# A change to a kernel

A Trainium2 kernel in Tile. Each change is traced through the code before it is run; then its result is given, and at the end why.

## The inputs

From the reference program:

~~~python
D_MODEL = 1024
BATCH = 1
SEQ = 256
DEPTH = 2
N_EVEN = (DEPTH + 1) // 2
N_ODD = DEPTH // 2
D_FF = 2816
RMS_EPS = 1e-6
ROPE_THETA = 10000.0
GLA_HEADS = 4
GLA_DK = 64
GLA_DV = 128
GLA_GATE_RANK = 16
GLA_GATE_TAU = 16.0
GLA_CHUNK = 64
POOL_WINDOWS = (2, 4, 8, 16)
POOL_GROUPS = 4
POOL_GROUP_DIM = 128
POOL_DIM = POOL_GROUPS * POOL_GROUP_DIM
ATT_HEADS = 8
ATT_KV_HEADS = 2
ATT_HEAD_DIM = 128
IDX_HEADS = 4
IDX_DIM = 64
TOPK_MAX = 256
Q_BLOCK = 128
EVEN_SIZES = (GLA_HEADS * GLA_DK, GLA_HEADS * GLA_DK, GLA_HEADS * GLA_DV, GLA_HEADS * GLA_DV, GLA_GATE_RANK, POOL_DIM)
EVEN_IN = sum(EVEN_SIZES)
EVEN_SPLITS = tuple(int(s) for s in np.cumsum(EVEN_SIZES)[:-1])
EVEN_MIX = GLA_HEADS * GLA_DV + POOL_DIM
ODD_SIZES = (ATT_HEADS * ATT_HEAD_DIM, ATT_KV_HEADS * ATT_HEAD_DIM, ATT_KV_HEADS * ATT_HEAD_DIM, IDX_HEADS * IDX_DIM, IDX_DIM, IDX_HEADS)
ODD_IN = sum(ODD_SIZES)
ODD_SPLITS = tuple(int(s) for s in np.cumsum(ODD_SIZES)[:-1])
DEPTH_2 = 1
def setup_inputs(seed=0):
    out = dict(first_inputs(seed))
    for name, value in second_inputs(seed + 1).items():
        if name != "x":
            out[name + "_2"] = value
    return out
def setup_inputs(seed=0):
    import zlib
    import numpy as np
    out = dict(_drawn_inputs(seed))
    spreads = {}
    factors = {'ffn2_norm': 3.265,
     'gla_out_norm': 3.535,
     'pool_scale': 2.679,
     'ffn1_norm_2': 6.562,
     'mix_norm_2': 8.0,
     'mla_q_lat_norm_2': 8.0,
     'mla_kv_lat_norm_2': 8.0,
     'mla_q_nope_gain_2': 8.0,
     'mla_q_rope_gain_2': 8.0,
     'mla_k_nope_gain_2': 8.0,
     'mla_k_rope_gain_2': 8.0,
     'fox_q_gain_2': 8.0,
     'fox_k_gain_2': 8.0,
     'b_gate_2': 37.188,
     'ffn2_norm_2': 7.416}
    for name, (base, spread) in spreads.items():
        noise = np.random.default_rng([zlib.crc32(name.encode()), seed]).standard_normal(out[name].shape)
        drawn = base * np.exp(spread * noise) if base else spread * noise
        out[name] = __import__('jax').numpy.asarray(drawn.astype(out[name].dtype))
    for name, factor in factors.items():
        out[name] = (out[name] * factor).astype(out[name].dtype)
    return out
~~~

## The kernel

This version passes the check below. Parts that the changes do not touch are left out, as marked.

~~~python
from contextlib import ExitStack
import numpy as np
import concourse.bass as bass
import concourse.tile as tile
from concourse import mybir
from concourse._compat import with_exitstack
F32 = mybir.dt.float32
F32R = mybir.dt.float32r
I32 = mybir.dt.int32
AF = mybir.ActivationFunctionType
ALU = mybir.AluOpType
AX = mybir.AxisListType
PSUM = bass.MemoryType.PSUM
P = 128
D = 1024
KD = 8
NT = 2
NFU = 22
PAIRS = (0, 1, 10)
HALF = 512
EPS = 1e-6
PIECE = 512
NEG = -1e30
TAKEN = -3e38
BEHIND = {("m2", "gate"): 1, ("m0", "o"): 3, ("m1", "o"): 2}
ALL_STAGES = ("f0", "m0", "f1", "f2", "m1", "f3", "f4", "m2", "f5")
GAIN_ROW = {s: i for i, s in enumerate(ALL_STAGES)}
FINAL_ROW = 9
LEVELS = (128, 64, 32, 16, 8, 4)
EV_U = 388
EV_COLS = 4 * EV_U
IDX_A = 324
MLA_A = 360
WINDOWS = (2, 4, 8, 16)
C_IDENT, C_TRI, C_CAUS, C_INV = 0, 128, 256, 512
C_COLS = 592
M_BAND, M_LEVEL, M_BASE = 0, 1536, 1920
M_COLS = 2048
E_POOLW, E_GB, E_PS = 0, 512, 514
R_ROWS = (192, 128, 32, 32, 8)
# ... lines 41 to 85 left out
def macaron_kernel(ctx, tc, stages, x, wstream, gains, consts, mconsts, pos, e_small, e_gw, e_on,
# ... lines 87 to 91 left out
    V = nc.vector
# ... lines 93 to 97 left out
    cst = ctx.enter_context(tc.tile_pool(name="cst", bufs=1))
    rawp = ctx.enter_context(tc.tile_pool(name="raw", bufs=3))
    wp = ctx.enter_context(tc.tile_pool(name="w", bufs=4))
    xtp = ctx.enter_context(tc.tile_pool(name="xt", bufs=2))
    gp = ctx.enter_context(tc.tile_pool(name="gain", bufs=1))
    tmp = ctx.enter_context(tc.tile_pool(name="tmp", bufs=2))
    psA = ctx.enter_context(tc.tile_pool(name="psA", bufs=4, space=PSUM))
    psG = ctx.enter_context(tc.tile_pool(name="psG", bufs=2, space=PSUM))
    psT = ctx.enter_context(tc.tile_pool(name="psT", bufs=2, space=PSUM))
    uid = [0]
    def T(pool, cols, tag, dt=F32, parts=P, bufs=None):
        uid[0] += 1
        shape = [parts] + (list(cols) if isinstance(cols, (list, tuple)) else [cols])
        kw = {} if bufs is None else {"bufs": bufs}
        return pool.tile(shape, dt, tag=tag, name=f"{tag}_{uid[0]}", **kw)
    def bank(pool):
        return T(pool, HALF, {id(psA): "acc", id(psG): "g", id(psT): "t"}[id(pool)])
# ... lines 115 to 131 left out
    def front():
        want = {mybir.EngineType.Activation, mybir.EngineType.DVE}
        found = []
        for i in reversed(nc.cur_bb.bb.instructions):
            if i.engine in want:
                want.discard(i.engine)
                found.append(i)
                if not want:
                    break
        return found
    def split_block(key, off, n, step, hi, lo, pool):
        src = wstream[off:off + P * n].rearrange("(p n) -> p n", p=P)
        for s in range(2):
            raw = T(pool, 1024, "raw", bufs=4) if pool else T(rawp, 1024, "raw")
            nc.sync.dma_start(raw[:, :step], src[:, s * step:(s + 1) * step])
            for c0 in range(0, step, PIECE):
                c1 = min(step, c0 + PIECE)
                sl = slice(s * step + c0, s * step + c1)
                last["hi"] = nc.scalar.copy(hi[:, sl], raw[:, c0:c1])
                last["lo"] = V.tensor_tensor(lo[:, sl], raw[:, c0:c1], hi[:, sl].bitcast(F32), op=ALU.subtract)
    def W3(key, k, n):
        hi, lo = W(key)
        return (hi[:, :k * n].rearrange("p (k n) -> p k n", n=n),
                lo[:, :k * n].rearrange("p (k n) -> p k n", n=n))
    def mm3(o_, ah, al, bh, bl, first, last):
        mm(o_, lhsT=ah, rhs=bh, start=first, stop=False)
        mm(o_, lhsT=ah, rhs=bl, start=False, stop=False)
        mm(o_, lhsT=al, rhs=bh, start=False, stop=last)
    def split_to(hi, lo, src):
        last["split"] = nc.scalar.copy(hi, src)
        V.tensor_tensor(lo, src, hi.bitcast(F32), op=ALU.subtract)
    last = {}
    def tsl(t):
        return slice(t * P, (t + 1) * P)
# ... lines 166 to 172 left out
    def load_gain(row, pool=None, tag="gain"):
        g = T(pool or gp, D, tag)
        nc.scalar.dma_start(g, gains[row].partition_broadcast(P))
        return g
    def rsqrt_of(ms, n, tag):
        rs = T(tmp, n, tag)
        nc.gpsimd.tensor_tensor(rs, ms, nhalf[:, :n], op=ALU.pow)
        return rs
    def inv_rms(t):
        ss = T(tmp, 2, "ss")
        for s in range(2):
            sq = T(tmp, HALF, "sq", bufs=1)
            act(sq, h[t][:, s * HALF:(s + 1) * HALF], AF.Square, scale=1.0 / 32.0,
                accum_out=ss[:, s:s + 1])
        ms = T(tmp, 1, "ms")
        V.scalar_tensor_tensor(ms, ss[:, 0:1], EPS, ss[:, 1:2], op0=ALU.add, op1=ALU.add)
        return rsqrt_of(ms, 1, "rs")
    def transpose_split(src, hi, lo, n):
        pt = bank(psT)
        for k in range(n):
            pe_t(pt[:, k * P:(k + 1) * P], src[:, k * P:(k + 1) * P], ident)
        split_to(hi, lo, pt[:, :n * P].rearrange("p (k n) -> p k n", n=P))
    def norm_to(t, gain, xt):
        rs = inv_rms(t)
        xns = []
        for s in range(2):
            sl = slice(s * HALF, (s + 1) * HALF)
            xns.append(T(tmp, HALF, "xn"))
            last["xn"] = V.scalar_tensor_tensor(xns[s], h[t][:, sl], rs, gain[:, sl], op0=ALU.mult, op1=ALU.mult)
        return Turns([lambda s=s: to_xt(xns[s], xt, t, s) for s in range(2)])
    def to_xt(xn, xt, t, s):
        transpose_split(xn, xt[0][:, 4 * s:4 * s + 4, tsl(t)], xt[1][:, 4 * s:4 * s + 4, tsl(t)], 4)
    def new_xt():
        both = T(xtp, [KD, 2, NT * P], "xt", F32R)
        return both[:, :, 0], both[:, :, 1], both.rearrange("p k a n -> p k (a n)")
    nexts, late, tail = {}, [], []
    class Turns:
        def __init__(self, parts):
            self.parts = list(parts)
        def one(self):
            if self.parts:
                self.parts.pop(0)()
        def __call__(self):
            while self.parts:
                self.one()
    def finish():
        if tail:
            tail.pop()()
    def finish_at(*at):
        turns = tail.pop() if tail else None
        return lambda k: turns.one() if turns and k in at else None
    def prepare(si):
        if si < len(stages):
            st = stages[si]
            nexts[si] = {"gain": load_gain(GAIN_ROW[st]), "xt": None}
    def xt_of(si):
        if nexts[si]["xt"] is None:
            nexts[si]["xt"] = new_xt()
        return nexts[si]["xt"]
    def after(si, t, acc, scale):
        nxt = si + 1
        final = nxt < len(stages) and nexts[nxt].get("final")
        if final:
            xg = []
            s1 = T(tmp, 2, "ss")
            s2 = T(tmp, 2, "ss2")
        if nxt == len(stages):
            q = 256
            for n in range(4):
                sl = slice(n * q, (n + 1) * q)
                V.scalar_tensor_tensor(h[t][:, sl], acc[n // 2][:, (n % 2) * q:(n % 2 + 1) * q], scale or 1.0, h[t][:, sl],
                                       op0=ALU.mult, op1=ALU.add)
                nc.sync.dma_start(out[tsl(t), sl], h[t][:, sl])
            return lambda: None
        for n in range(2):
            sl = slice(n * HALF, (n + 1) * HALF)
            if scale is None:
                V.tensor_tensor(h[t][:, sl], acc[n], h[t][:, sl], op=ALU.add)
            else:
                V.scalar_tensor_tensor(h[t][:, sl], acc[n], scale, h[t][:, sl], op0=ALU.mult, op1=ALU.add)
            if final:
                xn = T(tmp, HALF, "xn")
                V.tensor_tensor(xn, h[t][:, sl], final[:, sl], op=ALU.mult)
                for d, z in ((s1, h[t][:, sl]), (s2, xn)):
                    sq = T(tmp, HALF, "sq", bufs=1)
                    act(sq, z, AF.Square, scale=1.0 / 32.0, accum_out=d[:, n:n + 1])
                xg.append(xn)
        if final:
            ms = T(tmp, 2, "ms2")
            V.scalar_tensor_tensor(ms[:, 0:1], s1[:, 0:1], EPS, s1[:, 1:2], op0=ALU.add, op1=ALU.add)
            V.tensor_tensor(ms[:, 1:2], s2[:, 0:1], s2[:, 1:2], op=ALU.add)
            V.scalar_tensor_tensor(ms[:, 1:2], ms[:, 0:1], EPS, ms[:, 1:2], op0=ALU.mult, op1=ALU.add)
            rs = rsqrt_of(ms, 2, "rs2")
            for n in range(2):
                sl = slice(n * HALF, (n + 1) * HALF)
                V.scalar_tensor_tensor(xg[n], xg[n], rs[:, 1:2], nexts[nxt]["gain"][:, sl],
                                       op0=ALU.mult, op1=ALU.mult)
            def settle():
                act(h[t], h[t], AF.Copy, scale=rs[:, 0:1])
                nc.gpsimd.tensor_tensor(h[t], h[t], final, op=ALU.mult)
            late.append(settle)
            return Turns([lambda n=n: to_xt(xg[n], xt_of(nxt), t, n) for n in range(2)])
        elif nxt < len(stages):
            return norm_to(t, nexts[nxt]["gain"], xt_of(nxt))
        return lambda: None
    def proj(dst, key, n, xt, t, hook=None):
        for kh in range(2):
            wh, wl = W3(key + (kh,), 4, n)
            for k in range(4):
                kk = 4 * kh + k
                if hook:
                    hook(kk)
                mm3(dst, xt[0][:, kk, tsl(t)], xt[1][:, kk, tsl(t)], wh[:, k], wl[:, k], kk == 0, kk == 7)
    def out_proj(acc, xt, t, stage, js, first, last, hook=None):
        for j in js:
            wh, wl = W3((stage, "o", j), 2, D)
            for k in range(2):
                kk = 2 * j + k
                a, b = xt[0][:, kk, tsl(t)], xt[1][:, kk, tsl(t)]
                if hook:
                    hook(j, k)
                for n in range(2):
                    sl = slice(n * HALF, (n + 1) * HALF)
                    mm3(acc[n], a, b, wh[:, k, sl], wl[:, k, sl],
                        first and j == js[0] and k == 0, last and j == js[-1] and k == 1)
    def bc(ap, axis, shape):
        return ap.unsqueeze(axis).to_broadcast(shape)
    def start(pool):
        grow = T(pool, D, "grow", bufs=1)
        one = T(pool, P, "one", bufs=1)
        nc.gpsimd.memset(grow[:P - 1], 0.0)
        nc.vector.memset(one, 1.0)
        half = [slice(s * HALF, (s + 1) * HALF) for s in range(2)]
        nc.scalar.dma_start(grow[P - 1:P], gains[0:1])
        nc.scalar.dma_start(ident, consts[:, C_IDENT:C_IDENT + P])
# ... lines 308 to 315 left out
        def stir(n):
            for _ in range(n):
                keep(mm(spare, lhsT=idle[:, :P], rhs=idle, start=True, stop=True))
# ... lines 319 to 323 left out
        for kh in range(2):
            key = (stages[0], "gp", 0, kh)
            src = wstream[offs[key][0]:offs[key][0] + P * 2048].rearrange("(p n) -> p n", p=P)
            marks.append(front())
            wcache[key] = [T(wp, 2048, n, F32R) for n in ("hi", "lo")]
            for s in range(2):
                raw = T(pool, 1024, "raw", bufs=4) if kh else T(rawp, 1024, "raw")
                step = 1024 if kh else PIECE
                for c in range(0, 1024, step):
                    nc.sync.dma_start(raw[:, c:c + step], src[:, s * 1024 + c:s * 1024 + c + step])
                for c in range(2):
                    raws[kh, 2 * s + c] = raw[:, c * PIECE:(c + 1) * PIECE]
        def w_hi(kh, i):
            hi = wcache[stages[0], "gp", 0, kh][0]
            keep(nc.scalar.copy(hi[:, i * PIECE:(i + 1) * PIECE], raws[kh, i]))
        def w_lo(kh, i, eng=V):
            hi, lo = [z[:, i * PIECE:(i + 1) * PIECE] for z in wcache[stages[0], "gp", 0, kh]]
            keep(eng.tensor_tensor(lo, raws[kh, i], hi.bitcast(F32), op=ALU.subtract))
        def x_n(t, s):
            xn[t, s] = T(pool, HALF, "xns", bufs=4)
            keep(V.scalar_tensor_tensor(xn[t, s], h[t][:, half[s]], rs[t], gb[s], op0=ALU.mult, op1=ALU.mult))
        def x_tr(t, s):
            pt[t, s] = bank(psT)
            for k in range(4):
                keep(pe_t(pt[t, s][:, tsl(k)], xn[t, s][:, tsl(k)], ident))
        def x_part(t, s):
            to = [z[:, 4 * s:4 * s + 4, tsl(t)] for z in xt_of(0)[:2]]
            return to, pt[t, s].rearrange("p (k n) -> p k n", n=P)
        def x_hi(t, s):
            (hi, lo), src_ = x_part(t, s)
            keep(nc.scalar.copy(hi, src_))
        def x_lo(t, s):
            (hi, lo), src_ = x_part(t, s)
            keep(V.tensor_tensor(lo, src_, hi.bitcast(F32), op=ALU.subtract))
        def x_rs(t):
            ss = T(tmp, 2, "ss")
            keep(act(T(tmp, HALF, "sq", bufs=1), h[t][:, half[0]], AF.Square, scale=1.0 / 32.0,
                     accum_out=ss[:, 0:1]))
            keep(V.tensor_tensor_reduce(out=T(pool, HALF, "sqv"), in0=h[t][:, half[1]], in1=h[t][:, half[1]],
                                        scale=1.0 / D, scalar=0.0, op0=ALU.mult, op1=ALU.add,
                                        accum_out=ss[:, 1:2]))
            ms = T(tmp, 1, "ms")
            keep(V.scalar_tensor_tensor(ms, ss[:, 0:1], EPS, ss[:, 1:2], op0=ALU.add, op1=ALU.add))
            rs.append(rsqrt_of(ms, 1, "rs"))
# ... lines 368 to 378 left out
        x_tr(0, 1)
        w_lo(0, 1, nc.gpsimd)
        w_hi(0, 2)
        w_hi(0, 3)
        w_lo(0, 2)
        w_lo(0, 3, nc.gpsimd)
        x_tr(1, 0)
        x_hi(1, 0)
# ... lines 387 to 403 left out
    def ffn(si):
# ... lines 405 to 408 left out
        fp = ctx2.enter_context(tc.tile_pool(name=f"ffn{si}", bufs=2, reuse_waits="tile"))
# ... lines 410 to 412 left out
        def glu(ps_g, ps_u, n):
            th = T(fp, 256, "th")
            act(th[:, :n], ps_g, AF.Tanh, scale=0.5)
            sg = T(fp, 256, "sg")
            V.scalar_tensor_tensor(sg[:, :n], th[:, :n], 1.0, ps_g, op0=ALU.add, op1=ALU.mult)
            hu = T(fp, 256, "hu", bufs=3)
            V.scalar_tensor_tensor(hu[:, :n], sg[:, :n], 0.5, ps_u, op0=ALU.mult, op1=ALU.mult)
            return hu
        def hid(p):
            if p not in hh:
                hh[p] = [T(fp, [2, NT * P], f"hid{a}", F32R, bufs=3) for a in "hl"]
            return hh[p]
# ... lines 425 to 442 left out
        def g_tr(p, t):
            hu = pend.pop((p, t))
            pt = bank(psT)
            for m in range(2):
                pe_t(pt[:, tsl(m)], hu[:, tsl(m)], ident)
            hi, lo = hid(p)
            split_to(hi[:, :, tsl(t)], lo[:, :, tsl(t)], pt[:, :256].rearrange("p (m n) -> p m n", n=P))
# ... lines 450 to 465 left out
        def down(u, t, half=(0, 1)):
            if t not in acc:
                acc[t] = [bank(psA) for _ in range(2)]
            wh, wl = W3((st, "d", u // 2), 2, D)
            a, b = [z[:, u % 2, tsl(t)] for z in hh[u // 2]]
            for n in half:
                sl = slice(n * HALF, (n + 1) * HALF)
                mm3(acc[t][n], a, b, wh[:, u % 2, sl], wl[:, u % 2, sl], cnt[t, n] == 0, cnt[t, n] == NFU - 1)
                cnt[t, n] += 1
        if si == 0:
# ... lines 476 to 500 left out
            with ExitStack() as order:
                for m in front():
                    order.enter_context(tc.issue_after(m))
                prepare(1)
        else:
            seq = ((0, 0), (1, 0), (0, 1), (1, 1))
            for i, pt_ in enumerate(seq):
                g_as(*pt_, finish_at(2, 5) if i == 1 else lambda k: None)
                if i:
                    g_tr(*seq[i - 1])
# ... lines 511 to 531 left out
        down(a - 1, 0)
        g_as(c, 1, lambda k: g_tr(c, 0) if k == 2 else None, (0,))
        if si + 1 == len(stages):
            g_as(c, 1, parts=(1,))
            down(a, 0)
# ... lines 537 to 542 left out
                    down(u, 1, (n,))
            after(si, 1, acc[1], 0.5)
            return
        down(a, 0)
        down(b, 0)
        fin = after(si, 0, acc[0], 0.5)
        g_as(c, 1, parts=(1,))
        down(a - 2, 1)
        down(a - 1, 1)
        g_tr(c, 1)
        fin()
        down(a, 1)
        down(b, 1)
        tail.append(after(si, 1, acc[1], 0.5))
    def mixer_gla(si):
        st = stages[si]
        xt = xt_of(si)
        prepare(si + 1)
        sp = ctx2.enter_context(tc.tile_pool(name="gla", bufs=1, reuse_waits="tile"))
        mc = T(sp, M_COLS, "mc")
        nc.scalar.dma_start(mc, mconsts)
        es = T(sp, E_PS + 4, "es")
        nc.scalar.dma_start(es, e_small)
        gw = T(sp, 256, "gw", parts=16)
        nc.scalar.dma_start(gw, e_gw)
        on = T(sp, HALF, "on")
        nc.scalar.dma_start(on, e_on.partition_broadcast(P))
        pj = [T(sp, EV_COLS, f"pj{t}") for t in range(NT)]
        uu = [p[:, 16:16 + HALF] for p in pj]
        vv = [p[:, 528:528 + HALF] for p in pj]
        gg = [p[:, 1040:1040 + HALF] for p in pj]
        def unit(u, t, hook=None):
            ps = bank(psG)
            proj(ps[:, :EV_U], (st, "p", u), EV_U, xt, t, hook)
            dst = pj[t][:, u * EV_U:(u + 1) * EV_U]
            nc.scalar.copy(dst, ps[:, :EV_U])
        qk = [T(sp, HALF, f"qk{j}") for j in range(2)]
        def qk_unit(j):
            wh, wl = W3((st, "qk", j), 8, 256)
            ps = bank(psG)
            for m in range(2):
                for k in range(KD):
                    mm3(ps[:, m * 256:(m + 1) * 256], wh[:, k, tsl(m)], wl[:, k, tsl(m)],
                        xt[0][:, k], xt[1][:, k], k == 0, k == 7)
            act(qk[j], ps, AF.Copy, scale=(0.125, 1.0)[j])
        unit(0, 0, finish_at(6, 7))
        unit(0, 1)
        pt = bank(psT)
        for t in range(NT):
            pe_t(pt[:16, tsl(t)], pj[t][:, :16], ident)
        aT = T(sp, 256, "aT", parts=16)
        V.tensor_copy(aT, pt[:16, :256])
        zp = bank(psT)
        for m in range(2):
            mm(zp[:, m * 256:(m + 1) * 256], lhsT=gw[:, tsl(m)], rhs=aT, start=True, stop=True)
        az = T(sp, HALF, "az")
        mn = T(sp, HALF, "mn")
        for m in range(2):
            sl = slice(m * 256, (m + 1) * 256)
            gb = es[:, E_GB + m:E_GB + m + 1]
            act(az[:, sl], zp[:, sl], AF.Abs, bias=gb)
            V.tensor_scalar(mn[:, sl], zp[:, sl], gb, 0.0, op0=ALU.add, op1=ALU.min)
        act(az, az, AF.Exp, scale=-1.0)
        act(az, az, AF.Ln, bias=1.0)
        V.tensor_tensor(mn, mn, az, op=ALU.subtract)
        ones = T(sp, P, "ones")
        nc.gpsimd.memset(ones, 1.0)
        bb = T(sp, HALF, "bb")
        for c in range(4):
            V.tensor_tensor_scan(bb[:, tsl(c)], ones, mn[:, tsl(c)], 0.0, op0=ALU.mult, op1=ALU.add)
        unit(1, 0)
        qk_unit(0)
        qk_unit(1)
        S = T(sp, 2 * HALF, "S")
        nc.gpsimd.memset(S, 0.0)
        S8 = S.rearrange("p (e i) -> p e i", i=P)
        qb = []
        for i in range(3):
            qb.append(T(sp, HALF, f"qb{i + 1}"))
            nc.gpsimd.memset(qb[i], 0.0)
        def base_level():
            b4 = bb.rearrange("p (n c) -> p n c", c=2)
            d2 = T(sp, 256, "d2")
            V.tensor_tensor(d2, b4[:, :, 1], b4[:, :, 0], op=ALU.subtract)
            V.tensor_scalar(d2, d2, -960.0, None, op0=ALU.max)
            e2 = T(sp, HALF, "az")
            act(e2[:, :256], d2, AF.Exp, scale=1.0 / 16.0)
            act(e2[:, 256:], d2, AF.Exp, scale=-1.0 / 16.0)
            kd0 = T(sp, HALF, "kd", bufs=3)
            o2 = kd0.rearrange("p (n c) -> p n c", c=2)
            s2 = qk[1].rearrange("p (n c) -> p n c", c=2)
            nc.gpsimd.tensor_copy(o2[:, :, 0], s2[:, :, 0])
            V.tensor_tensor(o2[:, :, 1], s2[:, :, 1], e2[:, 256:], op=ALU.mult)
            qb0 = T(sp, 2 * HALF, "qb0")
            nc.gpsimd.memset(qb0, 0.0)
            for par in range(2):
                r = slice(par * 64, par * 64 + 64)
                dst = qb0.rearrange("p (c e n d) -> p c e n d", c=4, e=2, d=2)[r, :, par]
                src = qk[0].rearrange("p (c n d) -> p c n d", c=4, d=2)[r]
                nc.gpsimd.tensor_copy(dst[:, :, :, 0], src[:, :, :, 0])
                V.tensor_tensor(dst[:, :, :, 1], src[:, :, :, 1],
                                e2[:, :256].rearrange("p (c n) -> p c n", c=4)[r], op=ALU.mult)
            for t in range(NT):
                ps = bank(psA)
                for m in range(2):
                    c = m * NT + t
                    mm(ps[:, m * 256:(m + 1) * 256], lhsT=kd0[:, tsl(c)], rhs=qb0[:, c * 256:(c + 1) * 256],
                       start=True, stop=True)
                V.copy_predicated(S8[:, 4 * t:4 * t + 4], bc(mc[:, M_BASE:M_BASE + P].bitcast(I32), 1, [P, 4, P]),
                                  ps.rearrange("p (e i) -> p e i", i=P))
        levels = {}
        def prepare_level(li):
            L = LEVELS[li]
            hf = L // 2
            nb = HALF // L
            bl = bb.rearrange("p (n c s) -> p n c s", c=2, s=hf)
            ref = bl[:, :, 0, hf - 1:hf].to_broadcast([P, nb, hf])
            dd = T(sp, HALF, "dd", bufs=3)
            dv = dd.rearrange("p (n c s) -> p n c s", c=2, s=hf)
            nc.gpsimd.tensor_tensor(dv[:, :, 0], ref, bl[:, :, 0], op=ALU.subtract)
            nc.gpsimd.tensor_tensor(dv[:, :, 1], bl[:, :, 1], ref, op=ALU.subtract)
            act(dd, dd, AF.Exp, scale=1.0 / 16.0)
            kd = T(sp, HALF, "kd", bufs=3)
            nc.gpsimd.tensor_tensor(kd, qk[1], dd, op=ALU.mult)
            qd = qb[li % 3]
            n1 = P // L
            for par in range(2):
                r = slice(par * 64, par * 64 + 64)
                V.tensor_tensor(
                    qd.rearrange("p (c e n s) -> p c e n s", c=4, e=2, s=hf)[r, :, par],
                    qk[0].rearrange("p (c n d s) -> p c n d s", c=4, n=n1, d=2)[r, :, :, 1],
                    dd.rearrange("p (c n d s) -> p c n d s", c=4, n=n1, d=2)[r, :, :, 1], op=ALU.mult)
            levels[li] = (kd, qd, hf)
        def level(li):
            kd, qd, hf = levels.pop(li)
            ps = bank(psA)
            for t in range(NT):
                for m in range(2):
                    c = m * NT + t
                    mm(ps[:, (t * 2 + m) * P:(t * 2 + m + 1) * P], lhsT=kd[:, tsl(c)], rhs=qd[:, tsl(c)],
                       start=True, stop=True)
            msk = mc[:, M_LEVEL + 64 * li:M_LEVEL + 64 * (li + 1)].bitcast(I32)
            V.copy_predicated(
                S8.rearrange("p e (n c s) -> p e n c s", c=2, s=hf)[:, :, :, 1],
                bc(msk, 1, [P, 8, 64]).rearrange("p e (n s) -> p e n s", s=hf),
                ps.rearrange("p (e n s) -> p e n s", e=8, s=hf))
        mix = new_xt()
        pTs = [T(sp, HALF, "mn"), T(sp, HALF, "pT")]
        def pool_window(g2):
            ps = bank(psG)
            for gi in range(2):
                g = 2 * g2 + gi
                bands = [mc[:, M_BAND + (3 * g + i) * P:M_BAND + (3 * g + i + 1) * P] for i in range(3)]
                base = gi * 256
                mm(ps[:, base:base + P], lhsT=uu[0][:, tsl(g)], rhs=bands[0], start=True, stop=True)
                mm(ps[:, base + P:base + 256], lhsT=uu[1][:, tsl(g)], rhs=bands[1], start=True, stop=False)
                mm(ps[:, base + P:base + 256], lhsT=uu[0][:, tsl(g)], rhs=bands[2], start=False, stop=True)
            nc.scalar.copy(pTs[g2], ps)
        def pool_mix(g2):
            ps = bank(psG)
            for gi in range(2):
                g = 2 * g2 + gi
                mm(ps[:, gi * 256:(gi + 1) * 256], lhsT=es[:, E_POOLW + g * P:E_POOLW + (g + 1) * P],
                   rhs=pTs[g2][:, gi * 256:(gi + 1) * 256], start=True, stop=True)
            for gi in range(2):
                g = 2 * g2 + gi
                src = ps[:, gi * 256:(gi + 1) * 256]
                sc = es[:, E_PS + g:E_PS + g + 1]
                act(mix[0][:, 4 + g], src, AF.Copy, scale=sc)
                V.scalar_tensor_tensor(mix[1][:, 4 + g], src, sc, mix[0][:, 4 + g].bitcast(F32),
                                       op0=ALU.mult, op1=ALU.subtract)
        unit(1, 1)
        base_level()
        prepare_level(0)
        prepare_level(1)
        unit(2, 0)
        level(0)
        prepare_level(2)
        level(1)
        prepare_level(3)
        unit(2, 1)
        level(2)
        pool_window(0)
        prepare_level(4)
        level(3)
        unit(3, 0)
        prepare_level(5)
        level(4)
        pool_window(1)
        pool_mix(0)
        level(5)
        unit(3, 1)
        gn = []
        for t in range(NT):
            th = T(sp, HALF, "gth")
            act(th, gg[t], AF.Tanh, scale=0.5)
            V.scalar_tensor_tensor(th, th, 1.0, gg[t], op0=ALU.add, op1=ALU.mult)
            V.scalar_tensor_tensor(gg[t], th, 0.5, on, op0=ALU.mult, op1=ALU.mult)
            gn.append(gg[t])
        def gla_out(t):
            ps = bank(psG)
            for m in range(2):
                if t:
                    ml = slice(m * 256, (m + 1) * 256)
                    mm(ps[:, ml], lhsT=qe[:, tsl(m)], rhs=S1[:, ml], start=True, stop=False)
                for hd in (2 * m, 2 * m + 1):
                    mm(ps[:, tsl(hd)], lhsT=S8[:, 4 * t + hd], rhs=vv[t][:, tsl(hd)], start=t == 0,
                       stop=t == 0 or hd % 2 == 1)
            sq = T(sp, HALF, "gth")
            act(sq, ps, AF.Square, scale=P ** -0.5)
            ss = T(sp, 4, "gss", bufs=2)
            V.tensor_reduce(ss, sq.rearrange("p (e d) -> p e d", d=P), axis=AX.X, op=ALU.add)
            V.tensor_scalar(ss, ss, EPS, None, op0=ALU.add)
            rs = rsqrt_of(ss, 4, "grs")
            y = T(sp, HALF, "gy", bufs=2)
            for hd in range(4):
                V.scalar_tensor_tensor(y[:, tsl(hd)], ps[:, tsl(hd)], rs[:, hd:hd + 1], gn[t][:, tsl(hd)],
                                       op0=ALU.mult, op1=ALU.mult)
            return lambda: transpose_split(y, mix[0][:, 0:4, tsl(t)], mix[1][:, 0:4, tsl(t)], 4)
        pool_mix(1)
        fin0 = gla_out(0)
        b3 = bb.rearrange("p (m t i) -> p m t i", m=2, t=NT)
        q3 = qk[0].rearrange("p (m t i) -> p m t i", m=2, t=NT)
        k3 = qk[1].rearrange("p (m t i) -> p m t i", m=2, t=NT)
        kd1 = T(sp, 256, "kd1")
        kd1v = kd1.rearrange("p (m i) -> p m i", m=2)
        V.tensor_tensor(kd1v, b3[:, :, 0, P - 1:P].to_broadcast([P, 2, P]), b3[:, :, 0], op=ALU.subtract)
        act(kd1, kd1, AF.Exp, scale=1.0 / 16.0)
        V.tensor_tensor(kd1v, kd1v, k3[:, :, 0], op=ALU.mult)
        pt = bank(psT)
        for m in range(2):
            pe_t(pt[:, tsl(m)], kd1[:, tsl(m)], ident)
        kdT = T(sp, 256, "kdT")
        nc.scalar.copy(kdT, pt[:, :256])
        sps = bank(psT)
        S1 = T(sp, HALF, "S1")
        nc.gpsimd.memset(S1, 0.0)
        for m in range(2):
            ml = slice(m * 256, (m + 1) * 256)
            mm(sps[:, ml], lhsT=kdT[:, tsl(m)], rhs=vv[0][:, ml], start=True, stop=True)
        for par in range(2):
            r = slice(par * 64, par * 64 + 64)
            nc.scalar.copy(S1.rearrange("p (m e d) -> p m e d", m=2, e=2)[r, :, par],
                           sps.rearrange("p (m e d) -> p m e d", m=2, e=2)[r, :, par])
        qe = T(sp, 256, "qe")
        qev = qe.rearrange("p (m i) -> p m i", m=2)
        act(qev, b3[:, :, 1], AF.Exp, scale=1.0 / 16.0)
        V.tensor_tensor(qev, qev, q3[:, :, 1], op=ALU.mult)
        fin1 = gla_out(1)
        acc = [[bank(psA) for _ in range(2)] for _ in range(NT)]
        out_proj(acc[0], mix, 0, st, (2, 3), True, False)
        fin0()
        out_proj(acc[1], mix, 1, st, (2, 3), True, False)
        fin1()
        out_proj(acc[0], mix, 0, st, (0, 1), False, True)
        fin = after(si, 0, acc[0], None)
        out_proj(acc[1], mix, 1, st, (0, 1), False, True, lambda j, k: fin.one() if (j, k) == (1, 1) else None)
        fin()
        tail.append(after(si, 1, acc[1], None))
    rot = {}
    def rotary_tables():
        pi = T(cst, 4, "posi", I32)
        nc.scalar.dma_start(pi, pos)
        pf = T(cst, 4, "posf")
        V.tensor_copy(pf, pi)
        n = 2 * 64 + 2 * 16
        tabs = T(cst, [2, n], "tabs")
        magic = 12582912.0
        i2pi = 0.15915494309189535
        c1, c2, c3 = 6.28125, 0.0019350051879882812, 3.019916050561733e-07
        half_pi = 1.5707963267948966
        with tc.tile_pool(name="rot", bufs=1, reuse_waits="tile") as rp:
            ang = T(rp, n, "ang")
            for s in range(2):
                w, i0, base = ((64, 0, 0), (16, 64, 128))[s]
                for t in range(NT):
                    V.tensor_scalar(ang[:, base + t * w:base + (t + 1) * w], cc[:, C_INV + i0:C_INV + i0 + w],
                                    pf[:, 2 * s + t:2 * s + t + 1], None, op0=ALU.mult)
            for j in range(2):
                kk = T(rp, n, f"kk{j}")
                if j == 0:
                    V.tensor_scalar(kk, ang, i2pi, 0.25, op0=ALU.mult, op1=ALU.add)
                    V.tensor_scalar(kk, kk, magic, None, op0=ALU.add)
                else:
                    V.tensor_scalar(kk, ang, i2pi, magic, op0=ALU.mult, op1=ALU.add)
                V.tensor_scalar(kk, kk, magic, None, op0=ALU.subtract)
                rr = T(rp, n, f"rr{j}")
                V.scalar_tensor_tensor(rr, kk, -c1, ang, op0=ALU.mult, op1=ALU.add)
                V.scalar_tensor_tensor(rr, kk, -c2, rr, op0=ALU.mult, op1=ALU.add)
                V.scalar_tensor_tensor(rr, kk, -c3, rr, op0=ALU.mult, op1=ALU.add)
                if j == 0:
                    V.tensor_scalar(rr, rr, half_pi, None, op0=ALU.add)
                V.tensor_scalar(rr, rr, 3.1415925, -3.1415925, op0=ALU.min, op1=ALU.max)
                act(tabs[:, j], rr, AF.Sin)
        for t in range(NT):
            rot["att", t] = [tabs[:, j, t * 64:(t + 1) * 64] for j in range(2)]
            rot["idx", t] = [tabs[:, j, t * 64:(t + 1) * 64:2] for j in range(2)]
            rot["mla", t] = [tabs[:, j, 128 + t * 16:128 + (t + 1) * 16] for j in range(2)]
    def rope(pool, dst, src, heads, hw, tabs, tag, bufs=1, eng=None):
        eng = eng or V
        shape = [P, heads, 2, hw]
        n = heads * 2 * hw
        both = T(pool, 2 * n, tag, bufs=bufs)
        xcv, xsv = [both[:, j * n:(j + 1) * n].rearrange("p (e c f) -> p e c f", c=2, f=hw) for j in range(2)]
        for tab, z in zip(tabs, (xcv, xsv)):
            tb = tab.unsqueeze(1).unsqueeze(1) if len(tab.shape) == 2 else tab.unsqueeze(1)
            eng.tensor_tensor(z, src, tb.to_broadcast(shape), op=ALU.mult)
        eng.tensor_tensor(dst[:, :, 0], xcv[:, :, 0], xsv[:, :, 1], op=ALU.subtract)
        eng.tensor_tensor(dst[:, :, 1], xcv[:, :, 1], xsv[:, :, 0], op=ALU.add)
    def masked_softmax(pool, ps, mask, n, w, scale, ssum, bufs):
        sm = T(pool, HALF, "sm", bufs=bufs)
        mx = T(pool, 8, "mx", bufs=bufs)
        heads = [sm[:, i * w:(i + 1) * w] for i in range(n)]
        for i, z in enumerate(heads):
            V.tensor_tensor_reduce(out=z, in0=ps[:, i * w:(i + 1) * w], in1=mask, scale=1.0, scalar=TAKEN,
                                   op0=ALU.add, op1=ALU.max, accum_out=mx[:, i:i + 1])
        V.tensor_scalar(mx[:, 4:4 + n], mx[:, :n], -scale, None, op0=ALU.mult)
        for i, z in enumerate(heads):
            act(z, z, AF.Exp, scale=scale, bias=mx[:, 4 + i:5 + i], accum_out=ssum[:, i:i + 1])
        return sm, heads
    def mixer_dsa(si):
# ... lines 864 to 866 left out
        sp = ctx2.enter_context(tc.tile_pool(name="dsa", bufs=1, reuse_waits="tile"))
# ... lines 868 to 882 left out
            def fin():
                pt = bank(psT)
                for m in range(3):
                    pe_t(pt[:, tsl(m)], r[:, tsl(m)], ident)
                nc.scalar.copy(qiT[t], pt[:, :256])
                nc.scalar.copy(kiT[:, tsl(t)], pt[:, 256:384])
# ... lines 889 to 896 left out
            def fin():
                pt = bank(psT)
                for m in range(2):
                    pe_t(pt[:, tsl(m)], r[:, tsl(m)], ident)
                nc.scalar.copy(kT[:, :, tsl(t)], pt[:, :256].rearrange("p (g n) -> p g n", n=P))
            return fin
        def unit_q(u, t):
# ... lines 904 to 907 left out
            nc.scalar.copy(r, ps)
            rope(sp, rv, rv, 4, 64, rot["att", t], "rqp", eng=nc.gpsimd)
            def fin():
                pt = bank(psT)
                for m in range(4):
                    pe_t(pt[:, tsl(m)], r[:, tsl(m)], ident)
                nc.scalar.copy(qT[t][:, 4 * u:4 * u + 4], pt.rearrange("p (g n) -> p g n", n=P))
            return fin
        def select(t):
# ... lines 917 to 919 left out
            for m in range(2):
                for par in range(2):
                    r = slice(par * 64, par * 64 + 64)
                    mm(both[par][:, m * w:(m + 1) * w], lhsT=qiT[t][r, tsl(m)], rhs=kiT[r, :w], start=True, stop=True)
            for par in range(2):
                act(rl[:, par * HALF:par * HALF + 2 * w], both[par][:, :2 * w], AF.Relu)
            isc = [T(sp, 256, f"isc{t}{i}") for i in range(2)]
            cur = caus[t]
# ... lines 928 to 933 left out
            def rounds(lo, hi):
                for r in range(lo, hi):
                    m = m8[:, 8 * r:8 * r + 8]
                    V.max(out=m, in_=cur)
                    V.match_replace(out=cur, in_to_replace=m, in_values=cur, imm_value=TAKEN)
                if hi == 8:
                    V.tensor_scalar(bias[t], cur, -2e38, NEG, op0=ALU.is_gt, op1=ALU.mult)
                    V.tensor_tensor(bias[t], bias[t], caus[t], op=ALU.add)
# ... lines 942 to 944 left out
        def scores(t, g):
# ... lines 946 to 949 left out
            for b0 in range(0, 4, n):
                ps = bank(psG if t and g else psA)
                for i in range(n):
                    mm(ps[:, i * w:(i + 1) * w], lhsT=qT[t][:, 4 * g + b0 + i], rhs=kT[:, g, :w],
# ... lines 954 to 960 left out
        def values(t, g):
            pts = []
            for s in range(t + 1):
# ... lines 964 to 967 left out
                if s:
                    V.tensor_copy(pT, pt)
                else:
                    nc.scalar.copy(pT, pt)
                pts.append(pT)
# ... lines 973 to 977 left out
        fa0 = unit_a(0)
        fk0 = unit_kv(0, finish_at(5, 6))
        fa0()
        fa1 = unit_a(1)
# ... lines 982 to 1016 left out
    def mixer_mla(si):
# ... lines 1018 to 1020 left out
        sp = ctx2.enter_context(tc.tile_pool(name="mla", bufs=1, reuse_waits="tile"))
# ... lines 1022 to 1025 left out
        gcol = T(sp, 2, "gcol")
        nc.gpsimd.memset(gcol, 1.0)
        for j in range(2):
            V.tensor_tensor(gcol[0:64, j:j + 1], col[:, 2 * j:2 * j + 1], col[:, 2 * j + 1:2 * j + 2], op=ALU.mult)
        bg = T(sp, 16, "bg")
        nc.scalar.dma_start(bg, r_bg)
        V.tensor_scalar(bg, bg, 0.5, None, op0=ALU.mult)
        ones = T(sp, P, "ones")
        nc.gpsimd.memset(ones, 1.0)
        pa = [T(sp, MLA_A, f"pa{t}") for t in range(NT)]
        lf = T(sp, 32, "lf")
        def unit_a(t):
            ps = bank(psG)
            proj(ps[:, :MLA_A], (st, "a", 0), MLA_A, xt, t)
            nc.scalar.copy(pa[t], ps[:, :MLA_A])
            V.tensor_tensor(lf[:, 8 * t:8 * t + 8], ps[:, 352:360], row[:, 384:392], op=ALU.add)
        rowv = {"q": (0, 192), "kv": (192, 320), "kr": (320, 352)}
        lat, krot = {}, {}
        def latents(t):
            ss = T(sp, 3, "ss3", bufs=2)
            for i, (a, b) in enumerate(rowv.values()):
                sq = T(sp, 192, "sq3", bufs=1)
                act(sq[:, :b - a], pa[t][:, a:b], AF.Square, scale=(b - a) ** -0.5, accum_out=ss[:, i:i + 1])
            V.tensor_scalar(ss, ss, EPS, None, op0=ALU.add)
            rs = rsqrt_of(ss, 3, "rs3")
            for i, (a, b) in enumerate(rowv.values()):
                V.scalar_tensor_tensor(pa[t][:, a:b], pa[t][:, a:b], rs[:, i:i + 1], row[:, a:b],
                                       op0=ALU.mult, op1=ALU.mult)
# ... lines 1054 to 1057 left out
        def latents_t(t):
            pt = bank(psT)
            for i, (a, b) in enumerate(((0, P), (P, 192), (192, 320))):
                pe_t(pt[:b - a, tsl(i)], pa[t][:, a:b], ident)
            lh = T(sp, 3 * P, "lath", F32R)
            ll = T(sp, 3 * P, "latl", F32R)
            split_to(lh[:, :P], ll[:, :P], pt[:, :P])
            split_to(lh[:64, P:2 * P], ll[:64, P:2 * P], pt[:64, P:2 * P])
            split_to(lh[:, 2 * P:], ll[:, 2 * P:], pt[:, 2 * P:3 * P])
            lat[t] = (lh, ll)
        qT = {t: T(sp, [8, P], "qT", bufs=2) for t in range(NT)}
        kT = T(sp, [8, 256], "kT")
        vt = [T(sp, HALF, "vt", bufs=4) for _ in range(NT)]
        def to_channels(src, w, dst, scale):
            for g in range(2):
                pt = bank(psT)
                for e in range(4):
                    pe_t(pt[:w, tsl(e)], src[:, 4 * g + e, :w], ident)
                sv = pt[:w].rearrange("p (e n) -> p e n", n=P)
                if scale is None:
                    V.tensor_copy(dst[:w, 4 * g:4 * g + 4], sv)
                else:
                    act(dst[:w, 4 * g:4 * g + 4], sv, AF.Copy, scale=scale)
        qtabs = {}
        for t in range(NT):
# ... lines 1083 to 1088 left out
        def mla_q(t):
# ... lines 1090 to 1093 left out
            for c0, nh in ((0, 5), (5, 3)):
                ps = bank(psA)[:, :nh * 96]
                sl = slice(c0 * 96, (c0 + nh) * 96)
                mm3(ps, lh[:, :P], ll[:, :P], wh[:, 0, sl], wl[:, 0, sl], True, False)
                mm3(ps, lh[:64, P:2 * P], ll[:64, P:2 * P], wh[:64, 1, sl], wl[:64, 1, sl], False, True)
                sq = T(sp, HALF, "sqq", bufs=2)
                act(sq[:, :nh * 96], ps, AF.Square)
                sv = sq[:, :nh * 96].rearrange("p (e d) -> p e d", d=96)
                V.tensor_reduce(ss[:, c0:c0 + nh], sv[:, :, :64], axis=AX.X, op=ALU.add)
# ... lines 1103 to 1107 left out
            G = nc.gpsimd
# ... lines 1109 to 1113 left out
        def mla_kv(t):
# ... lines 1115 to 1118 left out
            for n in range(2):
                ps = bank(psA)
                sl = slice(n * HALF, (n + 1) * HALF)
                mm3(ps, lh[:, 2 * P:], ll[:, 2 * P:], wh[:, 0, sl], wl[:, 0, sl], True, True)
                pv = ps.rearrange("p (e d) -> p e d", d=P)
                sq = T(sp, HALF, "sqq", bufs=2)
                sv = sq[:, :256].rearrange("p (e d) -> p e d", d=64)
                act(sv, pv[:, :, :64], AF.Square, scale=0.125)
                V.tensor_reduce(ss[:, 4 * n:4 * n + 4], sv, axis=AX.X, op=ALU.add)
                nc.scalar.copy(vt[t].rearrange("p (e d) -> p e d", d=64)[:, 4 * n:4 * n + 4], pv[:, :, 64:])
                nc.scalar.copy(kf[:, 4 * n:4 * n + 4, :64], pv[:, :, :64])
            V.tensor_scalar(ss, ss, EPS, None, op0=ALU.add)
            rs = rsqrt_of(ss, 8, "rsk")
            nc.gpsimd.tensor_tensor(kf[:, :, :64], kf[:, :, :64], bc(rs, 2, [P, 8, 64]), op=ALU.mult)
            nc.gpsimd.tensor_copy(kf[:, :, 64:], bc(krot[t], 1, [P, 8, 32]))
            return lambda: to_channels(kf, 96, kT[:, :, tsl(t)], None)
        yT = new_xt()
# ... lines 1136 to 1170 left out
        def outputs(br, t):
            ops = opsd[br, t]
            rc = T(sp, 8, "rc", bufs=2)
            V.reciprocal(rc, sums[br, t])
            y = T(sp, HALF, "sqq", bufs=2)
            V.tensor_tensor(y.rearrange("p (e d) -> p e d", d=64), ops.rearrange("p (e d) -> p e d", d=64),
                            bc(rc, 2, [P, 8, 64]), op=ALU.mult)
            return lambda: transpose_split(y, yT[0][:, 4 * br:4 * br + 4, tsl(t)],
                                           yT[1][:, 4 * br:4 * br + 4, tsl(t)], 4)
# ... lines 1180 to 1198 left out
        def gate(m):
            wh, wl = W3((st, "gate", m), 8, 256)
            ps = bank(psG)
            for j in range(2):
                for k in range(KD):
                    mm3(ps[:, j * 256:(j + 1) * 256], wh[:, k, tsl(j)], wl[:, k, tsl(j)],
                        xt[0][:, k], xt[1][:, k], k == 0, k == 7)
            th = T(sp, HALF, f"tg{m}")
            for j in range(2):
                act(th[:, j * 256:(j + 1) * 256], ps[:, j * 256:(j + 1) * 256], AF.Tanh, scale=0.5,
                    bias=bg[:, 8 * j + m:8 * j + m + 1])
            ths.append(th)
# ... lines 1211 to 1317 left out
    for si, st in enumerate(stages):
        if stages[si:si + 2] == ("f3", "f4"):
            finp = span.enter_context(tc.tile_pool(name="fin", bufs=1, reuse_waits="tile"))
# ... lines 1321 to 1358 left out
    for li, L in enumerate(LEVELS):
# ... lines 1360 to 1365 left out
def ktiles(w, n):
    return w.reshape(n, P, w.shape[1]).transpose(1, 0, 2)
# ... lines 1368 to 1370 left out
    for li in range(2):
# ... lines 1372 to 1418 left out
        src = (brm, brf)[key[2]]
# ... lines 1420 to 1439 left out
def kernel(**inputs):
# ... lines 1441 to 1444 left out
    for name, v in arrange(inputs, ALL_STAGES).items():
        v = np.ascontiguousarray(v)
        arrays[f"in_{name}_dram"] = v
        args.append(nc.dram_tensor(f"in_{name}_dram", v.shape, mybir.dt.from_np(v.dtype), kind="ExternalInput").ap())
    args.append(nc.dram_tensor("out_0_dram", (NT * P, D), F32, kind="ExternalOutput").ap())
# ... lines 1450 to 1454 left out
~~~

## The check

Each version is built for the chip and then run in the instruction-level simulator with its race detector on. The run must end, and the outputs must be finite and agree with the reference within bounds. A version can fail by a data race, a semaphore race, a deadlock, NaN or inf, wrong values, a read of memory that it has not written, or a refusal by the build. The simulator fills memory that was never written with NaN and refuses most reads of bytes that still belong to an earlier tile. Tile gives a tile its slot at its first write; tiles of one tag take their slots in the order in which the code first writes them, while other ready work may be reordered; a deadlock over slots is found when the kernel is built.

## Change 1, to the kernel above

~~~diff
--- before.py
+++ after.py
@@ -585,7 +585,8 @@
                     mm3(ps[:, m * 256:(m + 1) * 256], wh[:, k, tsl(m)], wl[:, k, tsl(m)],
                         xt[0][:, k], xt[1][:, k], k == 0, k == 7)
             act(qk[j], ps, AF.Copy, scale=(0.125, 1.0)[j])
-        unit(0, 0, finish_at(6, 7))
+        unit(0, 0)
+        unit(1, 0, finish_at(3, 5))
         unit(0, 1)
         pt = bank(psT)
         for t in range(NT):
@@ -610,38 +611,60 @@
         bb = T(sp, HALF, "bb")
         for c in range(4):
             V.tensor_tensor_scan(bb[:, tsl(c)], ones, mn[:, tsl(c)], 0.0, op0=ALU.mult, op1=ALU.add)
-        unit(1, 0)
-        qk_unit(0)
-        qk_unit(1)
         S = T(sp, 2 * HALF, "S")
         nc.gpsimd.memset(S, 0.0)
         S8 = S.rearrange("p (e i) -> p e i", i=P)
-        qb = []
-        for i in range(3):
-            qb.append(T(sp, HALF, f"qb{i + 1}"))
-            nc.gpsimd.memset(qb[i], 0.0)
+        halves = (slice(0, 64), slice(64, P))
+        def cleared(tag, cols=HALF):
+            z = T(sp, cols, tag)
+            nc.gpsimd.memset(z, 0.0)
+            return z
+        qb = [cleared(f"qb{i}") for i in range(4)]
+        kz = [cleared(f"kz{i}") for i in range(2)]
+        qb0 = cleared("qb0", 2 * HALF)
+        dqs, dks = [], []
+        def prepare_decay(li):
+            hf = LEVELS[li] // 2
+            bl = bb.rearrange("p (n c s) -> p n c s", c=2, s=hf)
+            ref = bl[:, :, 0, hf - 1:hf].to_broadcast([P, HALF // (2 * hf), hf])
+            for z, a, b in ((dqs, bl[:, :, 1], ref), (dks, ref, bl[:, :, 0])):
+                d = T(sp, 256, "dq", bufs=3) if z is dqs else T(sp, 256, f"dk{li}")
+                V.tensor_tensor(d.rearrange("p (n s) -> p n s", s=hf), a, b, op=ALU.subtract)
+                act(d, d, AF.Exp, scale=1.0 / 16.0)
+                z.append(d)
+        b4 = bb.rearrange("p (n c) -> p n c", c=2)
+        d2 = T(sp, 256, "dq", bufs=3)
+        V.tensor_tensor(d2, b4[:, :, 1], b4[:, :, 0], op=ALU.subtract)
+        V.tensor_scalar(d2, d2, -960.0, None, op0=ALU.max)
+        e2 = T(sp, HALF, "az")
+        act(e2[:, :256], d2, AF.Exp, scale=1.0 / 16.0)
+        act(e2[:, 256:], d2, AF.Exp, scale=-1.0 / 16.0)
+        unit(1, 1)
+        qk_unit(0)
+        for par, r in enumerate(halves):
+            dst = qb0.rearrange("p (c e n d) -> p c e n d", c=4, e=2, d=2)[r, :, par]
+            src = qk[0].rearrange("p (c n d) -> p c n d", c=4, d=2)[r]
+            nc.gpsimd.tensor_copy(dst[:, :, :, 0], src[:, :, :, 0])
+            V.tensor_tensor(dst[:, :, :, 1], src[:, :, :, 1],
+                            e2[:, :256].rearrange("p (c n) -> p c n", c=4)[r], op=ALU.mult)
+        def prepare_queries(li):
+            hf, n1 = LEVELS[li] // 2, P // LEVELS[li]
+            for par, r in enumerate(halves):
+                V.tensor_tensor(
+                    qb[li % 4].rearrange("p (c e n s) -> p c e n s", c=4, e=2, s=hf)[r, :, par],
+                    qk[0].rearrange("p (c n d s) -> p c n d s", c=4, n=n1, d=2)[r, :, :, 1],
+                    dqs[li].rearrange("p (c n s) -> p c n s", c=4, n=n1)[r], op=ALU.mult)
+        for li in range(len(LEVELS)):
+            prepare_decay(li)
+            if li < 4:
+                prepare_queries(li)
+        qk_unit(1)
+        kd0 = T(sp, HALF, "kd0")
+        o2 = kd0.rearrange("p (n c) -> p n c", c=2)
+        s2 = qk[1].rearrange("p (n c) -> p n c", c=2)
+        nc.gpsimd.tensor_copy(o2[:, :, 0], s2[:, :, 0])
+        V.tensor_tensor(o2[:, :, 1], s2[:, :, 1], e2[:, 256:], op=ALU.mult)
         def base_level():
-            b4 = bb.rearrange("p (n c) -> p n c", c=2)
-            d2 = T(sp, 256, "d2")
-            V.tensor_tensor(d2, b4[:, :, 1], b4[:, :, 0], op=ALU.subtract)
-            V.tensor_scalar(d2, d2, -960.0, None, op0=ALU.max)
-            e2 = T(sp, HALF, "az")
-            act(e2[:, :256], d2, AF.Exp, scale=1.0 / 16.0)
-            act(e2[:, 256:], d2, AF.Exp, scale=-1.0 / 16.0)
-            kd0 = T(sp, HALF, "kd", bufs=3)
-            o2 = kd0.rearrange("p (n c) -> p n c", c=2)
-            s2 = qk[1].rearrange("p (n c) -> p n c", c=2)
-            nc.gpsimd.tensor_copy(o2[:, :, 0], s2[:, :, 0])
-            V.tensor_tensor(o2[:, :, 1], s2[:, :, 1], e2[:, 256:], op=ALU.mult)
-            qb0 = T(sp, 2 * HALF, "qb0")
-            nc.gpsimd.memset(qb0, 0.0)
-            for par in range(2):
-                r = slice(par * 64, par * 64 + 64)
-                dst = qb0.rearrange("p (c e n d) -> p c e n d", c=4, e=2, d=2)[r, :, par]
-                src = qk[0].rearrange("p (c n d) -> p c n d", c=4, d=2)[r]
-                nc.gpsimd.tensor_copy(dst[:, :, :, 0], src[:, :, :, 0])
-                V.tensor_tensor(dst[:, :, :, 1], src[:, :, :, 1],
-                                e2[:, :256].rearrange("p (c n) -> p c n", c=4)[r], op=ALU.mult)
             for t in range(NT):
                 ps = bank(psA)
                 for m in range(2):
@@ -652,27 +675,11 @@
                                   ps.rearrange("p (e i) -> p e i", i=P))
         levels = {}
         def prepare_level(li):
-            L = LEVELS[li]
-            hf = L // 2
-            nb = HALF // L
-            bl = bb.rearrange("p (n c s) -> p n c s", c=2, s=hf)
-            ref = bl[:, :, 0, hf - 1:hf].to_broadcast([P, nb, hf])
-            dd = T(sp, HALF, "dd", bufs=3)
-            dv = dd.rearrange("p (n c s) -> p n c s", c=2, s=hf)
-            nc.gpsimd.tensor_tensor(dv[:, :, 0], ref, bl[:, :, 0], op=ALU.subtract)
-            nc.gpsimd.tensor_tensor(dv[:, :, 1], bl[:, :, 1], ref, op=ALU.subtract)
-            act(dd, dd, AF.Exp, scale=1.0 / 16.0)
-            kd = T(sp, HALF, "kd", bufs=3)
-            nc.gpsimd.tensor_tensor(kd, qk[1], dd, op=ALU.mult)
-            qd = qb[li % 3]
-            n1 = P // L
-            for par in range(2):
-                r = slice(par * 64, par * 64 + 64)
-                V.tensor_tensor(
-                    qd.rearrange("p (c e n s) -> p c e n s", c=4, e=2, s=hf)[r, :, par],
-                    qk[0].rearrange("p (c n d s) -> p c n d s", c=4, n=n1, d=2)[r, :, :, 1],
-                    dd.rearrange("p (c n d s) -> p c n d s", c=4, n=n1, d=2)[r, :, :, 1], op=ALU.mult)
-            levels[li] = (kd, qd, hf)
+            hf = LEVELS[li] // 2
+            kd = kz[li % 2]
+            k4 = [z.rearrange("p (n c s) -> p n c s", c=2, s=hf)[:, :, 0] for z in (kd, qk[1])]
+            V.tensor_tensor(k4[0], k4[1], dks[li].rearrange("p (n s) -> p n s", s=hf), op=ALU.mult)
+            levels[li] = (kd, qb[li % 4], hf)
         def level(li):
             kd, qd, hf = levels.pop(li)
             ps = bank(psA)
@@ -711,27 +718,29 @@
                 act(mix[0][:, 4 + g], src, AF.Copy, scale=sc)
                 V.scalar_tensor_tensor(mix[1][:, 4 + g], src, sc, mix[0][:, 4 + g].bitcast(F32),
                                        op0=ALU.mult, op1=ALU.subtract)
-        unit(1, 1)
+        prepare_level(0)
+        unit(2, 0)
         base_level()
-        prepare_level(0)
+        level(0)
+        prepare_queries(4)
         prepare_level(1)
-        unit(2, 0)
-        level(0)
         prepare_level(2)
+        pool_window(0)
+        unit(2, 1)
         level(1)
+        prepare_queries(5)
         prepare_level(3)
-        unit(2, 1)
         level(2)
-        pool_window(0)
         prepare_level(4)
+        pool_mix(0)
+        unit(3, 0)
         level(3)
-        unit(3, 0)
         prepare_level(5)
+        pool_window(1)
         level(4)
-        pool_window(1)
-        pool_mix(0)
         level(5)
         unit(3, 1)
+        pool_mix(1)
         gn = []
         for t in range(NT):
             th = T(sp, HALF, "gth")
@@ -759,12 +768,11 @@
                 V.scalar_tensor_tensor(y[:, tsl(hd)], ps[:, tsl(hd)], rs[:, hd:hd + 1], gn[t][:, tsl(hd)],
                                        op0=ALU.mult, op1=ALU.mult)
             return lambda: transpose_split(y, mix[0][:, 0:4, tsl(t)], mix[1][:, 0:4, tsl(t)], 4)
-        pool_mix(1)
         fin0 = gla_out(0)
         b3 = bb.rearrange("p (m t i) -> p m t i", m=2, t=NT)
         q3 = qk[0].rearrange("p (m t i) -> p m t i", m=2, t=NT)
         k3 = qk[1].rearrange("p (m t i) -> p m t i", m=2, t=NT)
-        kd1 = T(sp, 256, "kd1")
+        kd1 = T(sp, 256, "dk0")
         kd1v = kd1.rearrange("p (m i) -> p m i", m=2)
         V.tensor_tensor(kd1v, b3[:, :, 0, P - 1:P].to_broadcast([P, 2, P]), b3[:, :, 0], op=ALU.subtract)
         act(kd1, kd1, AF.Exp, scale=1.0 / 16.0)
@@ -772,7 +780,7 @@
         pt = bank(psT)
         for m in range(2):
             pe_t(pt[:, tsl(m)], kd1[:, tsl(m)], ident)
-        kdT = T(sp, 256, "kdT")
+        kdT = T(sp, 256, "dk2")
         nc.scalar.copy(kdT, pt[:, :256])
         sps = bank(psT)
         S1 = T(sp, HALF, "S1")
~~~

### Trace

1. The diff, hunk by hunk.
 - Projection order: `unit(1, 0, finish_at(3, 5))` now precedes `unit(0, 1)`, touching the psG "g" banks, `pj`, and the pending transposes.
 - Set-up: `qb` becomes four tiles from `cleared(f"qb{i}")`. `kz` is two tiles tagged kz0 and kz1. `qb0 = cleared("qb0", 2 * HALF)` moves up. The base-level operands move out of `base_level`. Decays go to tags "dq" (bufs=3) and "dk0" to "dk5", and `kd0` gets its own tag.
 - `prepare_level` writes only the first half of each block of `kz[li % 2]`, on the Vector engine.
 - The call order of levels, units and pool steps changes, and `pool_mix(1)` moves earlier.
 - `kd1` and `kdT` take tags "dk0" and "dk2".

2. Projection order. `finish_at` pops the tail, whose two parts fill `xt` for t = 1. `unit(0, 0)` and `unit(1, 0)` read `xt` at `tsl(0)` only, and the hooks run at kk = 3 and kk = 5 of `unit(1, 0)`. `unit(0, 1)` reads `tsl(1)` after both. Its weights must survive `unit(1, 0)`: two key halves per unit make four blocks against `bufs=4` of `wp`. The body of `W` is left out, so nothing further is claimed about prefetch.

3. Who writes what `unit` now feeds? `pt` transposes `pj[t][:, :16]`, covered by u = 0 (columns 0 to 387) for both t. `uu` spans columns 16 to 527, so it needs u = 0 and 1. `pool_window(0)` now follows `unit(1, 1)` and `unit(2, 0)`, so those columns exist.

4. Tags of the cleared tiles. `qb = [cleared(f"qb{i}") for i in range(4)]` yields tags qb0, qb1, qb2, qb3, each with 512 columns. Then `qb0 = cleared("qb0", 2 * HALF)` asks for tag qb0 again with 1024 columns. The helper calls `T(sp, cols, tag)`, with no `bufs`. `T` passes the tag unchanged and makes only the `name` unique, so the pool's `bufs=1` stands. Tag qb0 therefore has one slot, sized to the larger tile, for two tiles: `qb[0]` and `qb0`. In the old code the list used `f"qb{i + 1}"`, that is qb1 to qb3, so qb0 was free for the base level.

5. Are the lifetimes of the two disjoint?
 - `qb[0]`: first written by its memset. Then written by `prepare_queries(0)`, read by the matmuls of `level(0)`, written again by `prepare_queries(4)` since 4 % 4 = 0, and read by `level(4)`. Its release depends on all of these.
 - `qb0`: first written by its own memset, after that of `qb[0]` in the code. Then written by the `for par, r in enumerate(halves)` loop and read by `base_level` through `rhs=qb0[:, c * 256:(c + 1) * 256]`.
 The lifetimes overlap. The second memset cannot obtain the slot until the matmuls of `level(4)` have been placed.

6. Could `level(4)` go ahead without `qb0`, so that the slot frees and the order repairs itself? Each level takes `ps = bank(psA)`, tag "acc" with 4 banks, and `base_level` takes two of that tag for t = 0 and t = 1. First writes of one tag keep code order, so the first matmul of `level(0)` comes after the first writes of the base banks. Those writes are the `mm` instructions that read `qb0`. The code calls `base_level()` ahead of `level(0)` and `level(4)`.
 There is a second tie: `prepare_queries(4)` overwrites `qb[0]` and must follow the `level(0)` matmuls that read it.
 The cycle is: memset of `qb0` waits for release of `qb[0]`; that waits for the `level(4)` matmuls; those wait behind the base banks of tag "acc"; those wait for `qb0`. Reordering other ready work opens no way round.

7. Could the reverse order be used, `qb0` first and `qb[0]` second? The code writes `qb[0]` first, and tiles of a tag are first written in code order, so that escape is closed. The overlap gives no stale read either, since the slot is never granted.

8. "dq" slots: 7 tiles on 3 slots. `d2` takes 0, levels 0 and 1 take 1 and 2, level 2 takes 0 after the `e2` activations, level 3 takes 1 after `prepare_queries(0)`, level 4 takes 2 after `prepare_queries(1)`, level 5 takes 0 after `prepare_queries(2)`. The last two stay live to their later uses with nobody behind them. This ring runs.

9. Stale halves of `kz`. `kz[0]` serves levels 0, 2 and 4. Level 0 writes positions 0 to 63 of each 128, level 2 positions 0 to 15 of each 32, so 16 to 31 keep level 0 values. These are rows (keys) of the product. The old `kd` filled those rows with other finite values too, and the `msk` predicate dropped them in a passing kernel. The memset leaves no NaN either.

10. `dk` reuse: `dks[0]` is last read in `prepare_level(0)` and `dks[2]` in `prepare_level(2)`, both ahead of `kd1` and `kdT`. "az" passes to `e2` after `mn` has consumed `az`. Space: removed are dd 1536, kd 1536, d2, kd1 and kdT 768 columns, 3840 in all; added are kz 1024, kd0 512, dq 768, dk 1536, also 3840. The total is unchanged, with `qb[0]` hidden in the slot of `qb0`.

11. Weighing. Step 6 holds on every schedule and is met while the scheduler allots slots, before any simulation. The remaining places give no earlier fault. The forecast is a deadlock over the single slot of tag "qb0", found at build.

Verdict before the run: it deadlocks (chance of passing: 3 in 100).

### Result

The version deadlocked.

~~~text
DeadlockException: Deadlock detected!
Tile qb0_424_2194 (needed by I-2195, InstMemset from kernel.py::620) is waiting for a slot of tag 'qb0' of pool 'gla' (bufs=1); all of that tag's slots are held by qb0_418_2182.
Tile gain_543_2933 (needed by I-2934, InstDMACopy from kernel.py::175) is waiting for a slot of tag 'gain' of pool 'gain' (bufs=1); all of that tag's slots are held by gain_380_1991.
Tile dk2_495_2686 (needed by I-2687, InstTensorCopy from kernel.py::784) is waiting for a slot of tag 'dk2' of pool 'gla' (bufs=1); all of that tag's slots are held by dk2_438_2315.
Tile raw_548_2947 (needed by I-2948, InstDMACopy from kernel.py::146) is waiting for a slot of tag 'raw' of pool 'raw' (bufs=3); all of that tag's slots are held by raw_524_2839, raw_525_2845, raw_547_2941.
If the tiles on a line above must be live at the same time, raise bufs= for their tag or give some of them another tag.
  line 1458, in kernel: with tile.TileContext(nc) as tc:
~~~

## Trying a fix

Steps 4 to 6 found this fault: the message's `qb0_424_2194`, the 1024-column base tile cleared at line 620, waits for the one slot that `qb0_418_2182`, `qb[0]`, holds. The `gain`, `dk2` and `raw` waits are likely followers. The base tile needs its own tag.

~~~diff
--- before.py
+++ after.py
@@ -622,5 +622,5 @@
         qb = [cleared(f"qb{i}") for i in range(4)]
         kz = [cleared(f"kz{i}") for i in range(2)]
-        qb0 = cleared("qb0", 2 * HALF)
+        qb0 = cleared("qbase", 2 * HALF)
         dqs, dks = [], []
         def prepare_decay(li):
@@ -660,5 +660,5 @@
                 prepare_queries(li)
         qk_unit(1)
-        kd0 = T(sp, HALF, "kd0")
+        kd0 = T(sp, HALF, "gth")
         o2 = kd0.rearrange("p (n c) -> p n c", c=2)
         s2 = qk[1].rearrange("p (n c) -> p n c", c=2)
~~~

With "qbase" apart, `base_level` no longer waits for `level(4)`. That tag split costs 512 columns; placing `kd0` in "gth" removes 512, so the pool keeps its size. `kd0` is last read by the base matmuls, and the first `th` comes later in the code, so this handover closes no cycle. Left-out weight prefetching under the new projection order, or a value fault that the deadlock hid, remains the main risk; a pass is likelier. Chance of passing: 84 in 100.

The patched version passed the check.

The run confirms that the separate "qbase" tag removes the deadlock and that the pool builds with `kd0` in "gth"; no run tested the second hunk alone, and the patched version was not run on a chip. The patch cures the fault and keeps the four query buffers. It gives up one freedom: the first `th` must wait for the base matmuls that read `kd0`. The printed code shows no other such tag clash.

## Why change 1 failed

The deciding rule comes from the pool's `bufs=1`, which stands because `cleared` gives `T` no `bufs`, while `T` hands on the tag unchanged: two tiles that are live together cannot share a one-slot tag, and a unique name does not separate them. Before the change the list used `f"qb{i + 1}"`, which left "qb0" to the base level's tile.

On a chip. The build stops while the instructions are being ordered, so no program exists and nothing reaches a chip.

The trace in hindsight. The forecast of the trace was right, and for the right cause. Steps 4 and 6 decide the case, and both hold.

Step 9 is false in part: "so 16 to 31 keep level 0 values". Level 0 writes positions 0 to 63 of each 128, so this holds only for the blocks of 32 within them; in positions 64 to 127 those places still hold the zeros of the memset.

Recounted and sound: seven "dq" tiles on three slots, and 3840 columns removed against 3840 added.

Step 9 also leans on mask contents whose making is left out, and step 2 on the unseen body of `W`. The failing version never reached simulation; the patched version ran with these parts unchanged and passed, so for the check neither hid a second fault.

To carry over. When a change renumbers tags built in a loop, or moves an allocation into a helper, list every tag string the pool then holds: two tiles of one `bufs=1` tag that are live together deadlock if the first's release depends on work behind the second.
